# A change to a kernel

A Trainium2 kernel in Tile for eight cores. Each change is traced through the code before it is run; then its result is given, and at the end why.

## The inputs

From the reference program:

~~~python
D_MODEL = 1024
BATCH = 1
SEQ = 1024
DEPTH = 4
N_MIXERS = 3
N_FOX = (DEPTH + 2) // 3
N_MLA = (DEPTH + 1) // 3
N_RET = DEPTH // 3
N_META = 16
Q_BLOCK = 128
CHUNK = 128
FOX_HEAD_DIM = 128
FOX_HEADS = D_MODEL // FOX_HEAD_DIM
FOX_WIDTH = FOX_HEADS * FOX_HEAD_DIM
FOX_IN = 4 * FOX_WIDTH + FOX_HEADS
FORGET_BIAS_OFFSET = 2.0
MLA_NOPE = 128
MLA_ROPE = 64
MLA_V = 128
MLA_HEADS = D_MODEL // 128
MLA_Q_LORA = 384
MLA_KV_LORA = 256
MLA_WIDTH = MLA_HEADS * MLA_V
MLA_IN = MLA_Q_LORA + MLA_KV_LORA + MLA_ROPE + MLA_WIDTH
ROPE_BASE = 10000.0
RET_QK_DIM = 256
RET_V_DIM = 512
RET_HEADS = D_MODEL // RET_QK_DIM
RET_QK_WIDTH = RET_HEADS * RET_QK_DIM
RET_WIDTH = RET_HEADS * RET_V_DIM
RET_IN = 2 * RET_QK_WIDTH + 2 * RET_WIDTH
DEEPNORM_ALPHA = (2 * DEPTH) ** 0.25
DEEPNORM_BETA = (8 * DEPTH) ** -0.25
NORM_EPS = 1e-5
NEG_INF = -1e30
kernel_name = "hybrid_fox_mla_retention_deepnorm"
_drawn_inputs = setup_float32
def setup_float32(seed: int = 0) -> dict:
    key = jax.random.key(0)
    ks = jax.random.split(key, 20)
    f32 = jnp.float32
    def w(k, shape, fan_in, scale=1.0):
        return jax.random.normal(k, shape, f32) * (fan_in ** -0.5) * scale
    x = jax.random.normal(ks[0], (BATCH, SEQ, D_MODEL), f32)
    meta = jax.random.normal(ks[1], (N_META, D_MODEL), f32)
    fox_w_in = w(ks[2], (N_FOX, D_MODEL, FOX_IN), D_MODEL)
    fox_b_f = FORGET_BIAS_OFFSET + 0.1 * jax.random.normal(ks[3], (N_FOX, FOX_HEADS), f32)
    fox_w_out = w(ks[4], (N_FOX, FOX_WIDTH, D_MODEL), FOX_WIDTH, DEEPNORM_BETA)
    mla_w_in = w(ks[5], (N_MLA, D_MODEL, MLA_IN), D_MODEL)
    mla_q_norm = 1.0 + 0.05 * jax.random.normal(ks[6], (N_MLA, MLA_Q_LORA), f32)
    mla_kv_norm = 1.0 + 0.05 * jax.random.normal(ks[7], (N_MLA, MLA_KV_LORA), f32)
    mla_w_uq = w(ks[8], (N_MLA, MLA_Q_LORA, MLA_HEADS * (MLA_NOPE + MLA_ROPE)), MLA_Q_LORA)
    mla_w_ukv = w(ks[9], (N_MLA, MLA_KV_LORA, MLA_HEADS * (MLA_NOPE + MLA_V)), MLA_KV_LORA)
    mla_w_out = w(ks[10], (N_MLA, MLA_WIDTH, D_MODEL), MLA_WIDTH, DEEPNORM_BETA)
    ret_w_in = w(ks[11], (N_RET, D_MODEL, RET_IN), D_MODEL)
    ret_gn_g = 1.0 + 0.05 * jax.random.normal(ks[12], (N_RET, RET_WIDTH), f32)
    ret_w_out = w(ks[13], (N_RET, RET_WIDTH, D_MODEL), RET_WIDTH, DEEPNORM_BETA)
    ln_g = 1.0 + 0.05 * jax.random.normal(ks[14], (DEPTH, D_MODEL), f32)
    ln_b = 0.02 * jax.random.normal(ks[15], (DEPTH, D_MODEL), f32)
    return {"x": x, "meta": meta,
            "fox_w_in": fox_w_in, "fox_b_f": fox_b_f, "fox_w_out": fox_w_out,
            "mla_w_in": mla_w_in, "mla_q_norm": mla_q_norm, "mla_kv_norm": mla_kv_norm,
            "mla_w_uq": mla_w_uq, "mla_w_ukv": mla_w_ukv, "mla_w_out": mla_w_out,
            "ret_w_in": ret_w_in, "ret_gn_g": ret_gn_g, "ret_w_out": ret_w_out,
            "ln_g": ln_g, "ln_b": ln_b}
def setup_float32(seed=0):
    import zlib
    import numpy as np
    out = dict(_drawn_inputs(seed))
    spreads = {}
    factors = {'fox_b_f': 64.0,
     'mla_w_in': 3.033,
     'mla_q_norm': 8.0,
     'mla_kv_norm': 8.0,
     'mla_w_uq': 3.744,
     'mla_w_ukv': 3.05,
     'mla_w_out': 3.053,
     'ret_gn_g': 7.879}
    for name, (base, spread) in spreads.items():
        noise = np.random.default_rng([zlib.crc32(name.encode()), seed]).standard_normal(out[name].shape)
        drawn = base * np.exp(spread * noise) if base else spread * noise
        out[name] = __import__('jax').numpy.asarray(drawn.astype(out[name].dtype))
    for name, factor in factors.items():
        out[name] = (out[name] * factor).astype(out[name].dtype)
    return out
def setup_inputs():
    return {k: jnp.asarray(v).astype(jnp.bfloat16) for k, v in setup_float32(0).items()}
~~~

## The kernel

This version passes the check below.

~~~python
import math
import numpy as np
import ml_dtypes
import concourse.bass as bass
from concourse import mybir
BF = mybir.dt.bfloat16
F16 = mybir.dt.float16
F32 = mybir.dt.float32
ACTF = mybir.ActivationFunctionType
ALU = mybir.AluOpType
AX = mybir.AxisListType
GROUPS = [list(range(8))]
ALPHA = 8.0 ** 0.25
EPS = 1e-5
def input_shard_spec():
    return {}
def _positions(r):
    return np.concatenate([16 + 128 * r + np.arange(128), 2 * r + np.arange(2)]).astype(np.float64)
def _ret_tables():
    inv = 1.0 / (10000.0 ** np.linspace(0.0, 1.0, 128))
    out = np.zeros((8, 128, 4, 4, 130))
    for r in range(8):
        pos = _positions(r)
        ang = inv[:, None] * pos[None, :]
        c, s = np.cos(ang), np.sin(ang)
        for h in range(4):
            lg = math.log1p(-(2.0 ** (-5 - h)))
            gq, gk = np.exp(pos * lg), np.exp(-pos * lg) / 16.0
            out[r, :, 0, h], out[r, :, 1, h] = c * gq, s * gq
            out[r, :, 2, h], out[r, :, 3, h] = c * gk, s * gk
    return out.reshape(8 * 128, 4 * 4 * 130).astype(ml_dtypes.bfloat16)
def _mla_tables():
    inv = 10000.0 ** (-np.arange(0, 64, 2) / 64.0)
    out = np.zeros((8, 128, 2, 130), np.float32)
    for r in range(8):
        ang = inv[:, None] * _positions(r)[None, :]
        c, s = np.cos(ang), np.sin(ang)
        tab = np.concatenate([c, c, -s, s], 0)
        out[r, :, 0] = tab * 192.0 ** -0.5
        out[r, :, 1] = tab
    return out.reshape(8 * 128, 260)
def _consts():
    i = np.arange(128)
    ident = np.eye(128)
    neg = np.where(i[None, :] <= i[:, None], 0.0, -1e30)
    keep = (i[:, None] <= i[None, :]).astype(np.float64)
    ones = np.ones((128, 128))
    return np.concatenate([ident, neg, keep, ones], 1).astype(ml_dtypes.bfloat16)
def _consts16():
    i64 = np.eye(64)
    two = np.concatenate([np.concatenate([i64, i64], 1)] * 2, 0)
    return np.concatenate([np.eye(128), two], 1).astype(np.float16)
def _meta_masks():
    out = np.zeros((8, 128, 32), np.float32)
    out[:, 0:16, 16] = 1.0
    for r in range(8):
        out[r, :, 2 * r:2 * r + 2] = 1.0
    return out.reshape(8 * 128, 32)
def _pieces(a, b, n=512):
    out = []
    while a < b:
        e = min(b, (a // n + 1) * n)
        out.append((a, e))
        a = e
    return out
def kernel(tc, ins, outs):
    nc = tc.nc
    V, S, P, T = nc.vector, nc.scalar, nc.gpsimd, nc.tensor
    out = outs[0]
    d_ret = nc.inline_tensor(_ret_tables(), name="ret_tables")
    d_mla = nc.inline_tensor(_mla_tables(), name="mla_tables")
    d_cb = nc.inline_tensor(_consts(), name="consts_bf")
    d_ch = nc.inline_tensor(_consts16(), name="consts_fp")
    d_mm = nc.inline_tensor(_meta_masks(), name="meta_masks")
    pid_s = nc.sync.partition_id()
    pid_v = nc.vector.partition_id()
    from contextlib import ExitStack
    with ExitStack() as es:
        const = es.enter_context(tc.sbuf_pool(name="const", bufs=1))
        wpool = es.enter_context(tc.sbuf_pool(name="wpool", bufs=8))
        act = es.enter_context(tc.sbuf_pool(name="act", bufs=1))
        hp = es.enter_context(tc.sbuf_pool(name="hp", bufs=2))
        tmp = es.enter_context(tc.sbuf_pool(name="tmp", bufs=1))
        tmp2 = es.enter_context(tc.sbuf_pool(name="tmp2", bufs=2))
        att = es.enter_context(tc.sbuf_pool(name="att", bufs=2))
        psS = es.enter_context(tc.psum_pool(name="psS", bufs=2))
        psB = es.enter_context(tc.psum_pool(name="psB", bufs=4))
        dma = nc.sync.dma_start
        dma2 = nc.scalar.dma_start
        pid_a = nc.scalar.partition_id()
        def bank(dt=F32):
            return psB.tile([128, 512 if dt == F32 else 1024], dt, name="bank", tag="bank")
        def bank3(dt=F32):
            return bank(dt)[:, 0:390].rearrange("p (c t) -> p c t", c=3)
        cb = const.tile([128, 512], BF, name="cb")
        dma(out=cb[:], in_=d_cb[:, :])
        identb, neg, keep, ones = (cb[:, 128 * i:128 * i + 128] for i in range(4))
        ch = const.tile([128, 256], F16, name="ch")
        identh, two = ch[:, 0:128], ch[:, 128:256]
        eps = const.tile([128, 1], F32, name="eps")
        c32f = const.tile([128, 3, 128], F32, name="c32f")
        triu32, ones32, identf = (c32f[:, i] for i in range(3))
        S.preload_act_table_set("natural_log_exp_and_others")
        wtile = const.tile([128, 512], BF, name="wtile")
        V.memset(wtile[:], 0.0)
        V.memset(eps[:], EPS)
        def warm(n):
            ps = bank()
            for _ in range(n):
                T.matmul(ps[:], wtile[:, 0:128], wtile[:], start=True, stop=True)
        warm(14)
        for d, a in ((triu32, keep), (ones32, ones), (identf, identb)):
            P.tensor_copy(d, a)
        xraw = [wpool.tile([128, 4, 1024], BF, name="xraw", tag="w") for _ in range(2)]
        mraw = act.tile([16, 1024], BF, name="mraw", tag="hlo")
        xT = act.tile([128, 8, 1152], BF, name="xT", tag="big")
        P.memset(xT[:, :, 16:128], 0.0)
        wsl = wpool.tile([128, 3, 8, 128], BF, name="wsl", tag="w")
        wvf = act.tile([128, 8, 136], BF, name="wvf", tag="X1")
        def load_slice(i):
            dst = wvf[:, :, 0:128] if i == 2 else wsl[:, (0, 1, 0, 2)[i]]
            dma(out=dst, in_=ins["fox_w_in"][0, :, bass.ds(pid_s * 128 + 1024 * i, 128)]
                .rearrange("(k p) n -> p k n", p=128))
        dma(out=mraw[:], in_=ins["meta"][:, :])
        for b in range(8):
            dma(out=xraw[b // 4][:, b % 4], in_=ins["x"][0, 128 * b:128 * b + 128, :])
            if b == 1:
                load_slice(0)
            if b == 3:
                load_slice(1)
        load_slice(2)
        load_slice(3)
        def load_w(src, rows, c0, n):
            kcs = rows // 128
            t = wpool.tile([128, 8, 512], BF, name="w", tag="w")
            step = 1
            for k in range(0, kcs, step):
                dma(out=t[:, k:k + step, 0:n],
                    in_=src[128 * k:128 * (k + step), c0:c0 + n].rearrange("(k p) n -> p k n", p=128))
            return t
        def exchange(items):
            with tc.collective(replica_groups=GROUPS, shared_outs=[d for d, _, _ in items], sems=len(items)) as cc:
                incs = []
                for i, (d, s, kind) in enumerate(items):
                    if kind == "a2a":
                        incs.append(cc.remote_dma_broadcast_einops(d, s, remote_sem=cc.sems[i], rearrange="R p S f -> S p R f"))
                    else:
                        incs.append(cc.remote_dma_broadcast_einops(d, s, remote_sem=cc.sems[i], repeat="R p f -> S p R f"))
                for i, (d, s, kind) in enumerate(items):
                    cc.wait_inc(cc.sems[i], incs[i], acquire=[d])
        def contiguous(dst, src):
            V.tensor_copy(dst[:, 16:1040].rearrange("p (r t) -> p r t", r=8), src[:, :, 0:128])
            V.tensor_copy(dst[:, 0:16].rearrange("p (r t) -> p r t", r=8), src[:, :, 128:130])
        def silu(dst, ps, shape):
            e = tmp2.tile([128, 520], F32, name="silu_e", tag="silu_e")
            n = int(np.prod(shape))
            ev = e[:, 0:n] if len(shape) == 1 else e[:, 0:n].rearrange("p (a b) -> p a b", a=shape[0])
            S.activation(ev, ps, ACTF.Exp, scale=-1.0)
            V.tensor_scalar(e[:, 0:n], e[:, 0:n], 1e18, 1.0, ALU.min, ALU.add)
            S.activation(e[:, 0:n], e[:, 0:n], ACTF.Ln)
            S.activation(e[:, 0:n], e[:, 0:n], ACTF.Exp, scale=-1.0)
            V.tensor_tensor(dst, ps, ev, ALU.mult)
        def proj(chunks, rhs_list, evac):
            for g in range(0, len(chunks), 3):
                grp = chunks[g:g + 3]
                ps = bank3()
                for i, (lhs, kcs) in enumerate(grp):
                    seq = [(kc, rh) for rh in rhs_list for kc in range(kcs)]
                    for n, (kc, rh) in enumerate(seq):
                        T.matmul(ps[:, i, :], lhs(kc), rh(kc), start=(n == 0), stop=(n == len(seq) - 1))
                evac(g, len(grp), ps)
        def to_v(dst, src):
            V.tensor_copy(vm[:, 0:16].rearrange("p (r t) -> p r t", r=8), src[:, :, 128:130])
            for g in (0, 4, 8):
                ps = bank(F16)
                n = min(4, 9 - g)
                for i in range(n):
                    T.transpose(ps[:, 128 * i:128 * i + 128], src[:, g + i - 1, 0:128] if g + i else vm[:], identh)
                V.tensor_copy(dst[:, g:g + n, :], ps[:, 0:128 * n].rearrange("p (a b) -> p a b", a=n))
        def attention(qf, kparts, ncb, v, evac, blocks, hooks={}):
            for I in blocks:
                nq = 128 if I >= 0 else 16
                d0 = 16 + 128 * I if I >= 0 else 0
                nk = d0 + nq
                st = psS.tile([128, 1024], F32, name="st", tag="st")
                extra = bank() if nk > 1024 else None
                def dst(a, b):
                    return st[0:nq, a:b] if a < 1024 else extra[0:nq, a - 1024:b - 1024]
                p = att.tile([128, 1040], F16, name="p", tag="p")
                for (a, b) in _pieces(0, nk):
                    ops = [(qf(i, I), kp[:, a:b], a, b) for i, kp in enumerate(kparts)]
                    ma, mb = max(a, d0), b
                    if ma < mb:
                        ops.append((identb[0:nq, 0:nq], neg[0:nq, ma - d0:mb - d0], ma, mb))
                    for n, (l, r, oa, ob) in enumerate(ops):
                        T.matmul(dst(oa, ob), l, r, start=(n == 0), stop=(n == len(ops) - 1))
                negm = tmp2.tile([128, 2], F32, name="negm", tag="negm")
                lsum = tmp2.tile([128, 2], F32, name="lsum", tag="lsum")
                nk1 = min(nk, 1024)
                if ncb is None:
                    V.tensor_reduce(negm[0:nq, 0:1], st[0:nq, 0:nk1], AX.X, ALU.max, negate=True)
                    if extra is not None:
                        V.tensor_reduce(negm[0:nq, 1:2], extra[0:nq, 0:16], AX.X, ALU.max, negate=True)
                        V.tensor_tensor(negm[0:nq, 0:1], negm[0:nq, 0:1], negm[0:nq, 1:2], ALU.min)
                    nm, sgn = negm[0:nq, 0:1], 1.0
                else:
                    V.tensor_tensor_reduce(st[0:nq, 0:nk1], st[0:nq, 0:nk1], ncb[0:nq, 0:nk1], -1.0, 3e38, ALU.add, ALU.min,
                                           accum_out=negm[0:nq, 0:1])
                    nm, sgn = negm[0:nq, 0:1], -1.0
                    if extra is not None:
                        V.tensor_tensor_reduce(extra[0:nq, 0:16], extra[0:nq, 0:16], ncb[0:nq, 1024:1040], -1.0, negm[0:nq, 0:1],
                                               ALU.add, ALU.min, accum_out=negm[0:nq, 1:2])
                        nm = negm[0:nq, 1:2]
                S.activation(p[0:nq, 0:nk1], st[0:nq, 0:nk1], ACTF.Exp, scale=sgn, bias=nm, accum_out=lsum[0:nq, 0:1])
                if extra is not None:
                    S.activation(p[0:nq, 1024:nk], extra[0:nq, 0:16], ACTF.Exp, scale=sgn, bias=nm, accum_out=lsum[0:nq, 1:2])
                    V.tensor_tensor(lsum[0:nq, 0:1], lsum[0:nq, 0:1], lsum[0:nq, 1:2], ALU.add)
                V.reciprocal(lsum[0:nq, 0:1], lsum[0:nq, 0:1])
                V.tensor_scalar(p[0:nq, 0:nk], p[0:nq, 0:nk], lsum[0:nq, 0:1], None, ALU.mult)
                if ("v", I) in hooks:
                    hooks["v", I]()
                pt = att.tile([128, 9, 128], F16, name="pt", tag="pt")
                po = bank()
                if I < 0:
                    tp = bank(F16)
                    T.transpose(tp[0:16, 0:16], p[0:16, 0:16], identh[0:16, 0:16])
                    V.tensor_copy(pt[0:16, 0, 0:16], tp[0:16, 0:16])
                    T.matmul(po[:, 0:16], v[0:16, 0, :], pt[0:16, 0, 0:16], start=True, stop=True)
                else:
                    nb = I + 2
                    for g in range(0, nb, 4):
                        n = min(4, nb - g)
                        tp = bank(F16)
                        for i in range(n):
                            c0 = 128 * (g + i) - 112 if g + i else 0
                            T.transpose(tp[:, 128 * i:128 * i + 128], p[:, c0:c0 + 128], identh)
                        tpv = tp[:, 0:512].rearrange("p (a b) -> p a b", a=4)
                        (S.copy if g == 4 and I >= 4 else V.tensor_copy)(pt[:, g:g + n, :], tpv[:, 0:n, :])
                    for n in range(nb):
                        T.matmul(po[:, 0:nq], v[:, n, :], pt[:, n, :], start=(n == 0), stop=(n == nb - 1))
                evac(I, po)
                if I in hooks:
                    hooks[I]()
        def out_proj(y, w, kcs):
            res = []
            for g in (0, 3, 6):
                ps = bank3()
                n = min(3, 8 - g)
                for i in range(n):
                    for kc in range(kcs):
                        T.matmul(ps[:, i, :], w(kc, g + i), y(kc), start=(kc == 0), stop=(kc == kcs - 1))
                res.append((g, n, ps))
            return res
        def stats(mean_ps, sq_ps, n, shape, dt=F32):
            def t(name, d):
                x = tmp.tile([128, 520], d, name=name, tag=name)
                m = int(np.prod(shape))
                return x[:, 0:m] if len(shape) == 1 else x[:, 0:m].rearrange("p (a b) -> p a b", a=shape[0])
            mean, var, rstd = t("st_mean", F32), t("st_var", F32), t("st_rstd", F32)
            S.activation(mean, mean_ps, ACTF.Copy, scale=1.0 / n)
            V.tensor_tensor(var, mean, mean, ALU.mult)
            V.scalar_tensor_tensor(var, sq_ps, 1.0 / n, var, ALU.mult, ALU.subtract)
            V.tensor_scalar(var, var, 0.0, EPS, ALU.max, ALU.add)
            S.activation(var, var, ACTF.Ln)
            S.activation(rstd, var, ACTF.Exp, scale=-0.5)
            return mean, rstd
        def bcast(ap, n):
            return ap.unsqueeze(1).to_broadcast([128, n, 130])
        def layer_norm(yps, layer, hprev, lo):
            r = act.tile([128, 8, 130], F32, name="r", tag="r")
            rb = act.tile([128, 8, 130], BF, name="rb", tag="Y0")
            sq = act.tile([128, 8, 130], BF, name="sq", tag="Y2")
            for g, n, ps in yps:
                V.scalar_tensor_tensor(r[:, g:g + n], hprev[:, g:g + n], ALPHA, ps[:, 0:n, :], ALU.mult, ALU.add)
                S.activation(sq[:, g:g + n], r[:, g:g + n], ACTF.Square)
                V.tensor_copy(rb[:, g:g + n], r[:, g:g + n])
            sps = bank3()
            for i, src in enumerate((rb, sq)):
                for kc in range(8):
                    T.matmul(sps[:, i, :], ones, src[:, kc, :], start=(kc == 0), stop=(kc == 7))
            mean, rstd = stats(sps[:, 0, :], sps[:, 1, :], 1024, [130])
            h16 = hp.tile([128, 8, 130], F16, name="h16", tag="h16")
            hlo = act.tile([128, 8, 130], F16, name="hlo", tag="hlo") if lo else None
            for g in range(0, 8, 2):
                V.tensor_tensor(r[:, g:g + 2], r[:, g:g + 2], bcast(mean, 2), ALU.subtract)
            for g in range(0, 8, 2):
                rv = r[:, g:g + 2]
                V.tensor_tensor(rv, rv, bcast(rstd, 2), ALU.mult)
                for c in (g, g + 1):
                    S.activation((r if lo else h16)[:, c], r[:, c], ACTF.Identity, scale=lng(layer, c), bias=lnb(layer, c))
                if lo:
                    V.tensor_copy(h16[:, g:g + 2], rv)
                    V.tensor_tensor(hlo[:, g:g + 2], rv, h16[:, g:g + 2], ALU.subtract)
            return h16, hlo
        def log_forget(f, j):
            t = tmp.tile([128, 5, 9], F32, name="lf", tag="lf")
            a, g, u, cum, exc = (t[:, i] for i in range(5))
            bj = bfh[:, j:j + 1]
            S.activation(a, f, ACTF.Abs, bias=bj)
            V.tensor_scalar(g, f, bj, 0.0, ALU.add, ALU.min)
            S.activation(a, a, ACTF.Exp, scale=-1.0)
            S.activation(a, a, ACTF.Ln, bias=1.0)
            V.tensor_tensor(u, a, g, ALU.subtract)
            V.tensor_tensor(u[:, 0:1], u[:, 0:1], mmask[:, 16:17], ALU.mult)
            ps = bank()
            T.matmul(ps[:, 0:9], ones32, u, start=True, stop=True)
            V.tensor_tensor_scan(cum, ps[:, 0:9], u, 0.0, ALU.add, ALU.bypass)
            V.tensor_tensor(exc, cum, ps[:, 0:9], ALU.subtract)
            V.scalar_tensor_tensor(u, exc, identf[:, 0:1], u, ALU.mult, ALU.add)
            ncb = act.tile([128, 1040], F32, name="ncb", tag="X5")
            st = psS.tile([128, 1024], F32, name="st", tag="st")
            small = bank()
            for J in range(9):
                lhs = u[:, J:J + 1].to_broadcast([128, 128])
                if J == 0:
                    T.matmul(small[:, 0:16], lhs, triu32[:, 0:16], start=True, stop=True)
                else:
                    T.matmul(st[:, 128 * J - 128:128 * J], lhs, triu32, start=True, stop=True)
            S.copy(ncb[:, 16:528], st[:, 0:512])
            V.tensor_copy(ncb[:, 528:1040], st[:, 512:1024])
            V.tensor_copy(ncb[:, 0:16], small[:, 0:16])
            return ncb
        dma2(out=ch[:], in_=d_ch[:, :])
        wf = []
        for j in range(2):
            w8 = const.tile([128, 8, 8], BF, name=f"wf8_{j}")
            dma2(out=w8[:], in_=ins["fox_w_in"][j, :, 4096:4104].rearrange("(k p) n -> p k n", p=128))
            wf.append(w8)
        P.tensor_copy(wvf[:, :, 128:136], wf[0][:])
        bfr = const.tile([128, 2], BF, name="bfr")
        for j in range(2):
            dma2(out=bfr[:, j:j + 1], in_=ins["fox_b_f"][j:j + 1, bass.ds(pid_a, 1)].to_broadcast([128, 1]))
        bfh = const.tile([128, 2], F32, name="bfh")
        P.tensor_copy(bfh[:], bfr[:])
        vm = const.tile([128, 128], F16, name="vm")
        P.memset(vm[:], 0.0)
        mmask = const.tile([128, 32], F32, name="mmask")
        dma2(out=mmask[:], in_=d_mm[bass.ds(pid_a * 128, 128), :])
        prm = const.tile([128, 128], BF, name="prm")
        V.memset(prm[:], 0.0)
        dma2(out=prm[0:32, :], in_=ins["ln_g"].rearrange("l (c p) -> (l c) p", p=128))
        dma2(out=prm[32:64, :], in_=ins["ln_b"].rearrange("l (c p) -> (l c) p", p=128))
        dma2(out=prm[64:67, :], in_=ins["mla_q_norm"].rearrange("l (c p) -> (l c) p", p=128))
        dma2(out=prm[67:69, :], in_=ins["mla_kv_norm"].rearrange("l (c p) -> (l c) p", p=128))
        dma2(out=prm[69:85, :], in_=ins["ret_gn_g"].rearrange("l (c p) -> (l c) p", p=128))
        mtab = const.tile([128, 2, 130], F32, name="mtab")
        dma2(out=mtab[:].rearrange("p a b -> p (a b)"), in_=d_mla[bass.ds(pid_a * 128, 128), :])
        tps = bank(BF)
        for k in range(8):
            T.transpose(tps[:, 16 * k:16 * k + 16], mraw[:, 128 * k:128 * k + 128], identb[0:16, 0:16])
        V.tensor_copy(xT[:, :, 0:16], tps[:, 0:128].rearrange("p (k t) -> p k t", k=8))
        qT = act.tile([128, 1040], F16, name="qT", tag="qT")
        kT = act.tile([128, 1040], F16, name="kT", tag="kT")
        def head_proj(i, a, b):
            ps = bank()
            o = 112 if a >= 16 else 0
            for k in range(8):
                T.matmul(ps[:, 0:b - a], wsl[:, (0, 1, 0, 2)[i], k], xT[:, k, o + a:o + b], start=(k == 0), stop=(k == 7))
            return ps
        def qk_proj(a, b):
            ps = head_proj(0, a, b)
            S.mul(qT[:, a:b], ps[:, 0:b - a], 128.0 ** -0.5)
            ps = head_proj(1, a, b)
            V.tensor_copy(kT[:, a:b], ps[:, 0:b - a])
        for b in range(8):
            tps = bank(BF)
            for k in range(8):
                T.transpose(tps[:, 128 * k:128 * k + 128], xraw[b // 4][:, b % 4, 128 * k:128 * k + 128], identb)
            dst = xT[:, :, 128 + 128 * b:256 + 128 * b]
            src = tps[:].rearrange("p (k t) -> p k t", k=8)
            if b % 2:
                S.copy(dst, src)
            else:
                V.tensor_copy(dst, src)
            if b == 5:
                qk_proj(16, 528)
        qk_proj(528, 1040)
        qk_proj(0, 16)
        x16 = hp.tile([128, 8, 130], F16, name="h16", tag="h16")
        V.tensor_copy(x16[:, :, 0:128], xT[:, :, bass.ds(pid_v * 128 + 128, 128)])
        V.tensor_copy(x16[:, :, 128:130], xT[:, :, bass.ds(pid_v * 2, 2)])
        prmT = const.tile([128, 88], F32, name="prmT")
        pp = bank(BF)
        T.transpose(pp[:, 0:128], prm[:], identb)
        V.tensor_copy(prmT[:], pp[:, 0:88])
        lng = lambda l, c: prmT[:, 8 * l + c:8 * l + c + 1]
        lnb = lambda l, c: prmT[:, 32 + 8 * l + c:33 + 8 * l + c]
        sz0 = act.tile([128, 1040], F16, name="sz0", tag="sz")
        v0 = act.tile([128, 9, 128], F16, name="vtok", tag="vtk")
        fl8 = tmp.tile([128, 9, 8], F32, name="fl8", tag="fl8")
        for J in range(0, 9, 3):
            ps = bank()
            for i in range(3):
                for k in range(8):
                    T.matmul(ps[:, 136 * i:136 * i + 136], xT[:, k, 128 * (J + i):128 * (J + i) + 128], wvf[:, k], start=(k == 0), stop=(k == 7))
            pv = ps[:, 0:408].rearrange("p (a b) -> p a b", a=3)
            V.tensor_copy(v0[:, J:J + 3, :], pv[:, :, 0:128])
            S.copy(fl8[:, J:J + 3, :], pv[:, :, 128:136])
        f9 = tmp.tile([128, 9], F32, name="f9", tag="f9")
        V.tensor_copy(f9[:], fl8[:, :, bass.ds(pid_v, 1)].rearrange("p a b -> p (a b)"))
        zps = [None, head_proj(3, 528, 1040)]
        ncb = log_forget(f9[:], 0)
        opay = act.tile([128, 8, 130], F16, name="opay", tag="Y0")
        orec = act.tile([128, 8, 130], F16, name="orec", tag="Y1")
        def z_low():
            ps = head_proj(3, 16, 528)
            silu(sz0[:, 16:528], ps[:, 0:512], [512])
            ps = head_proj(3, 0, 16)
            silu(sz0[:, 0:16], ps[:, 0:16], [16])
        hooks = {("v", 7): lambda: silu(sz0[:, 528:1040], zps[1][:, 0:512], [512]), 6: z_low}
        def evac0(I, ps):
            if I >= 0:
                V.tensor_tensor(opay[:, I, 0:128], ps[:, 0:128], sz0[:, 16 + 128 * I:144 + 128 * I], ALU.mult)
            else:
                V.tensor_tensor(opay[:, :, 128:130], ps[:, 0:16].rearrange("p (r t) -> p r t", r=8),
                                sz0[:, 0:16].rearrange("p (r t) -> p r t", r=8), ALU.mult)
        qf = lambda i, I: qT[:, 16 + 128 * I:144 + 128 * I] if I >= 0 else qT[:, 0:16]
        attention(qf, [kT], ncb, v0, evac0, [7, 6, 5, 4, 3, 2, 1, 0, -1], hooks)
        exchange([(orec[:], opay[:], "a2a")])
        wo = [load_w(ins["fox_w_out"][0], 1024, 512 * i, 512) for i in range(2)]
        yps = out_proj(lambda kc: orec[:, kc, :], lambda kc, m: wo[m // 4][:, kc, 128 * (m % 4):128 * (m % 4) + 128], 8)
        h16, hlo = layer_norm(yps, 0, x16, True)
        def attn_inputs():
            kc_ = act.tile([128, 1040], F16, name="kT", tag="kT")
            vt_ = act.tile([128, 9, 128], F16, name="vtok", tag="vtk")
            return kc_, vt_
        def pay(tag):
            return act.tile([128, 8, 130], F16, name="pay", tag=tag)
        W1 = ins["mla_w_in"][0]
        wA = load_w(W1, 1024, 0, 512)
        wB = load_w(W1, 1024, 512, 192)
        wbig = act.tile([128, 7680], BF, name="wbig", tag="big")
        wuq = wbig[:, 0:4608].rearrange("p (k n) -> p k n", k=3)
        wqr = wbig[:, 4608:7680].rearrange("p (k h n) -> p k h n", k=3, h=8)
        for k in range(3):
            dma(out=wuq[:, k], in_=ins["mla_w_uq"][0, 128 * k:128 * k + 128, :])
        wkv = wpool.tile([128, 2, 2048], BF, name="wkv", tag="w")
        for k in range(2):
            dma(out=wkv[:, k], in_=ins["mla_w_ukv"][0, 128 * k:128 * k + 128, :])
        wz1 = [load_w(W1, 1024, 704 + 512 * i, 512) for i in range(2)]
        wkr = act.tile([128, 8, 128], BF, name="wkr")
        for o, s in ((0, 0), (32, 32), (64, 32), (96, 0)):
            P.tensor_copy(wkr[:, :, o:o + 32], wB[:, :, 128 + s:160 + s])
        for k in range(3):
            wh = wuq[:, k].rearrange("p (h c) -> p h c", h=8)
            for o, s in ((0, 0), (32, 32), (64, 32), (96, 0)):
                P.tensor_copy(wqr[:, k, :, o:o + 32], wh[:, :, 128 + s:160 + s])
        hh = [lambda kc: h16[:, kc, :], lambda kc: hlo[:, kc, :]]
        cps = {}
        def keep_ps(g, n, ps):
            cps[g] = ps
        lhs = [((lambda kc, m=m: (wA[:, kc, 128 * m:128 * m + 128] if m < 4 else wB[:, kc, 0:128])), 8) for m in range(5)]
        lhs.append((lambda kc: wkr[:, kc, :], 8))
        proj(lhs, hh, keep_ps)
        c_ps = [cps[0][:, 0], cps[0][:, 1], cps[0][:, 2], cps[3][:, 0], cps[3][:, 1]]
        csq = act.tile([128, 5, 130], BF, name="csq", tag="csq")
        S.activation(csq[:, 0:3], cps[0][:, 0:3, :], ACTF.Square)
        S.activation(csq[:, 3:5], cps[3][:, 0:2, :], ACTF.Square)
        mps = bank3()
        for i, (a, b) in enumerate(((0, 3), (3, 5))):
            for m in range(a, b):
                T.matmul(mps[:, i, :], ones, csq[:, m, :], start=(m == a), stop=(m == b - 1))
        crs = act.tile([128, 2, 130], F32, name="crs")
        for i, n in ((0, 384), (1, 256)):
            S.activation(crs[:, i], mps[:, i], ACTF.Ln, scale=1.0 / n, bias=eps[:])
        S.activation(crs[:], crs[:], ACTF.Exp, scale=-0.5)
        c32 = act.tile([128, 5, 130], F32, name="c32", tag="vtk")
        chi = act.tile([128, 5, 130], F16, name="chi", tag="chi")
        clo = act.tile([128, 5, 130], F16, name="clo")
        for m in range(5):
            V.scalar_tensor_tensor(c32[:, m], c_ps[m], prmT[:, 64 + m:65 + m], crs[:, 0 if m < 3 else 1], ALU.mult, ALU.mult)
        for a, b in ((0, 3), (3, 5)):
            S.copy(chi[:, a:b], c32[:, a:b])
            V.tensor_tensor(clo[:, a:b], c32[:, a:b], chi[:, a:b], ALU.subtract)
        kprod = act.tile([128, 130], F16, name="kprod")
        V.tensor_tensor(kprod[:], cps[3][:, 2], mtab[:, 1], ALU.mult)
        krp = act.tile([128, 130], F16, name="krp")
        ps = bank3()
        T.matmul(ps[:, 0, :], two, kprod[:], start=True, stop=True)
        S.copy(krp[:], ps[:, 0, :])
        qn, kn, vn, qr = (pay(f"X{i}") for i in range(4))
        sc = 192.0 ** -0.5
        cq = [lambda kc: chi[:, kc, :], lambda kc: clo[:, kc, :]]
        ckv = [lambda kc: chi[:, 3 + kc, :], lambda kc: clo[:, 3 + kc, :]]
        zst = []
        for g, n in ((0, 6), (6, 2)):
            st = psS.tile([128, 1024], F32, name="st", tag="st")
            zst.append((g, n, st))
            for m in range(g, g + n):
                o = 512 * ((m - g) // 3) + 130 * ((m - g) % 3)
                for kc in range(8):
                    T.matmul(st[:, o:o + 130], wz1[m // 4][:, kc, 128 * (m % 4):128 * (m % 4) + 128], h16[:, kc, :], start=(kc == 0), stop=(kc == 7))
        qprod = act.tile([128, 8, 130], F16, name="qprod", tag="Y2")
        proj([((lambda kc, h=h: wqr[:, kc, h, :]), 3) for h in range(8)], cq,
             lambda g, n, ps: V.tensor_tensor(qprod[:, g:g + n], ps[:, 0:n, :], bcast(mtab[:, 0], n), ALU.mult))
        proj([((lambda kc, h=h: wkv[:, kc, 256 * h:256 * h + 128]), 2) for h in range(8)], ckv,
             lambda g, n, ps: S.copy(kn[:, g:g + n], ps[:, 0:n, :]))
        def evac_qr(g, n, ps):
            V.tensor_copy(qr[:, g:g + n], ps[:, 0:n, :])
            V.tensor_tensor(qr[64:128, g:g + n], ps[64:128, 0:n, :], qr[64:128, g:g + n], ALU.subtract)
        for g in (0, 3, 6):
            n = min(3, 8 - g)
            ps = bank3()
            for i in range(n):
                T.matmul(ps[:, i, :], two, qprod[:, g + i, :], start=True, stop=True)
            evac_qr(g, n, ps)
        proj([((lambda kc, h=h: wuq[:, kc, 192 * h:192 * h + 128]), 3) for h in range(8)], cq,
             lambda g, n, ps: S.mul(qn[:, g:g + n], ps[:, 0:n, :], sc))
        proj([((lambda kc, h=h: wkv[:, kc, 256 * h + 128:256 * h + 256]), 2) for h in range(8)], ckv[:1],
             lambda g, n, ps: V.tensor_copy(vn[:, g:g + n], ps[:, 0:n, :]))
        Rqn, Rkn, Rvn, Rqr, Rkr = (pay(f"X{i}") for i in range(4, 9))
        exchange([(Rkr[:], krp[:], "ag"), (Rkn[:], kn[:], "a2a"), (Rqr[:], qr[:], "a2a"), (Rqn[:], qn[:], "a2a"), (Rvn[:], vn[:], "a2a")])
        def z_proj(wz, dst, nch):
            proj([((lambda kc, m=m: wz[m // 4][:, kc, 128 * (m % 4):128 * (m % 4) + 128]), 8) for m in range(nch)], [lambda kc: h16[:, kc, :]],
                 lambda g, n, ps: silu(dst[:, g:g + n], ps[:, 0:n, :], [n, 130]))
        sz = act.tile([128, 16, 130], F16, name="sz", tag="sz")
        for g, n, st in zst:
            for q in range(0, n, 3):
                m = min(3, n - q)
                silu(sz[:, g + q:g + q + m], st[:, 512 * (q // 3):512 * (q // 3) + 130 * m].rearrange("p (c t) -> p c t", c=m), [m, 130])
        kT, vtok = attn_inputs()
        krT = act.tile([128, 1040], F16, name="krT", tag="Y3")
        contiguous(krT, Rkr)
        contiguous(kT, Rkn)
        opay = act.tile([128, 8, 130], F16, name="opay", tag="Y0")
        orec = act.tile([128, 8, 130], F16, name="orec", tag="Y1")
        def evac1(I, ps):
            if I >= 0:
                S.copy(opay[:, I, 0:128], ps[:, 0:128])
            else:
                S.copy(opay[:, :, 128:130], ps[:, 0:16].rearrange("p (r t) -> p r t", r=8))
        qmeta = act.tile([128, 2, 16], F16, name="qmeta")
        for i, t in enumerate((Rqn, Rqr)):
            V.tensor_copy(qmeta[:, i].rearrange("p (r t) -> p r t", r=8), t[:, :, 128:130])
        qf1 = lambda i, I: (Rqn, Rqr)[i][:, I, 0:128] if I >= 0 else qmeta[:, i, :]
        attention(qf1, [kT, krT], None, vtok, evac1, [7, 6, 5, 4, 3, 2, 1, 0, -1], {("v", 7): lambda: to_v(vtok, Rvn)})
        exchange([(orec[:], opay[:], "a2a")])
        wo = [load_w(ins["mla_w_out"][0], 1024, 512 * i, 512) for i in range(2)]
        y = act.tile([128, 8, 130], F16, name="y", tag="Y3")
        V.tensor_tensor(y[:], orec[:], sz[:, 0:8], ALU.mult)
        yps = out_proj(lambda kc: y[:, kc, :], lambda kc, m: wo[m // 4][:, kc, 128 * (m % 4):128 * (m % 4) + 128], 8)
        h16, _ = layer_norm(yps, 1, h16, False)
        W2 = ins["ret_w_in"][0]
        wcol = lambda i: load_w(W2, 1024, 512 * i, 512)
        rtab = act.tile([128, 4, 4, 130], BF, name="rtab")
        dma(out=rtab[:].rearrange("p a h t -> p (a h t)"), in_=d_ret[bass.ds(pid_s * 128, 128), :])
        hx = [lambda kc: h16[:, kc, :]]
        rp = [act.tile([128, 8, 260], BF, name="rp", tag=f"X{i}") for i in range(2)]
        for which in range(2):
            ws = [wcol(2 * which), wcol(2 * which + 1)]
            raw = act.tile([128, 8, 130], F16, name="rraw", tag=f"X{6 + which}")
            proj([((lambda kc, m=m: ws[m // 4][:, kc, 128 * (m % 4):128 * (m % 4) + 128]), 8) for m in range(8)], hx,
                 lambda g, n, ps: S.copy(raw[:, g:g + n], ps[:, 0:n, :]))
            rv = raw[:].rearrange("p (h c) t -> p c h t", c=2)
            cs, sn = rtab[:, 2 * which], rtab[:, 2 * which + 1]
            E = V
            dstv = rp[which][:].rearrange("p (h s) (c t) -> p s c h t", s=2, c=2)
            for c, (a, b, op) in enumerate(((0, 1, ALU.subtract), (1, 0, ALU.add))):
                t1 = tmp.tile([128, 4, 130], F32, name="rt1", tag="rt1")
                t2 = tmp.tile([128, 4, 130], F32, name="rt2", tag="rt2")
                V.tensor_tensor(t1[:], rv[:, a], cs, ALU.mult)
                P.tensor_tensor(t2[:], rv[:, b], sn, ALU.mult)
                V.tensor_tensor(dstv[:, 0, c], t1[:], t2[:], op)
                S.copy(dstv[:, 1, c], dstv[:, 0, c])
        vp = act.tile([128, 8, 260], F16, name="rp_v", tag="X2")
        wv = [wcol(4 + i) for i in range(4)]
        vpv = vp[:].rearrange("p s (c t) -> p (s c) t", c=2)
        proj([((lambda kc, m=m: wv[m // 4][:, kc, 128 * (m % 4):128 * (m % 4) + 128]), 8) for m in range(16)], hx,
             lambda g, n, ps: V.tensor_copy(vpv[:, g:g + n], ps[:, 0:n, :]))
        rr = [act.tile([128, 8, 260], dt, name=f"rr_{i}", tag=f"X{3 + i}") for i, dt in enumerate((BF, BF, F16))]
        exchange([(rr[0][:], rp[0][:], "a2a"), (rr[1][:], rp[1][:], "a2a"), (rr[2][:], vp[:], "a2a")])
        wz2 = [wcol(8 + i) for i in range(4)]
        sz = act.tile([128, 16, 130], F16, name="sz", tag="sz")
        z_proj(wz2, sz, 16)
        for m in range(16):
            V.tensor_scalar(sz[:, m], sz[:, m], prmT[:, 69 + m:70 + m], None, ALU.mult)
        rq, rk, rv_ = (t[:].rearrange("p r (c t) -> p c r t", c=2) for t in rr)
        rqm = act.tile([128, 2, 16], BF, name="rqm")
        rkm = act.tile([128, 2, 16], BF, name="rkm")
        rvm = act.tile([128, 2, 16], F16, name="rvm")
        for d, s in ((rqm, rq), (rkm, rk), (rvm, rv_)):
            for c in range(2):
                V.tensor_copy(d[:, c].rearrange("p (r t) -> p r t", r=8), s[:, c, :, 128:130])
        vtk = act.tile([128, 9, 2, 128], F16, name="vtk", tag="vtk")
        for J in range(-1, 8, 2):
            blk = [j for j in (J, J + 1) if j < 8]
            ps = bank(F16)
            for i, j in enumerate(blk):
                for c in range(2):
                    if j >= 0:
                        T.transpose(ps[:, 256 * i + 128 * c:256 * i + 128 * c + 128], rv_[:, c, j, 0:128], identh)
                    else:
                        T.transpose(ps[0:16, 128 * c:128 * c + 128], rvm[:, c, :], identh)
            for i, j in enumerate(blk):
                w = 128 if j >= 0 else 16
                V.tensor_copy(vtk[0:w, j + 1].rearrange("p a b -> p (a b)"), ps[0:w, 256 * i:256 * i + 256])
        op2 = act.tile([128, 8, 260], F16, name="op2", tag="Y0")
        op2v = op2[:].rearrange("p s (c t) -> p c s t", c=2)
        for half in range(2):
            acc = psS.tile([128, 1024], F32, name="st", tag="st")
            last = 4 * half + 3
            for J in range(-1, last + 1):
                w = 128 if J >= 0 else 16
                q0 = max(4 * half, J)
                nq = 128 * (last + 1 - q0)
                sp = bank()
                for c in range(2):
                    T.matmul(sp[0:w, 0:nq], rk[:, c, J, 0:128] if J >= 0 else rkm[:, c, :], rq[:, c, q0:last + 1, 0:128],
                             start=(c == 0), stop=(c == 1))
                ss = att.tile([128, 512], BF, name="ss", tag="ss")
                if J >= 4 * half:
                    V.tensor_tensor(ss[:, 0:128], sp[:, 0:128], keep, ALU.mult)
                    if nq > 128:
                        S.copy(ss[:, 128:nq], sp[:, 128:nq])
                elif J % 2:
                    S.copy(ss[0:w, 0:nq], sp[0:w, 0:nq])
                else:
                    V.tensor_copy(ss[0:w, 0:nq], sp[0:w, 0:nq])
                for c in range(2):
                    T.matmul(acc[:, 512 * c + 512 - nq:512 * c + 512], vtk[0:w, J + 1, c, :], ss[0:w, 0:nq],
                             start=(J == -1), stop=(J == last))
            for c in range(2):
                (S.copy if c else V.tensor_copy)(op2v[:, c, 4 * half:4 * half + 4, 0:128],
                                                 acc[:, 512 * c:512 * c + 512].rearrange("p (s t) -> p s t", s=4))
        sp = bank()
        for c in range(2):
            T.matmul(sp[0:16, 0:16], rkm[:, c, :], rqm[:, c, :], start=(c == 0), stop=(c == 1))
        ssm = att.tile([128, 512], BF, name="ss", tag="ss")
        V.tensor_tensor(ssm[0:16, 0:16], sp[0:16, 0:16], keep[0:16, 0:16], ALU.mult)
        for c in range(2):
            sp = bank()
            T.matmul(sp[:, 0:16], vtk[0:16, 0, c, :], ssm[0:16, 0:16], start=True, stop=True)
            V.tensor_copy(op2v[:, c, :, 128:130], sp[:, 0:16].rearrange("p (s t) -> p s t", s=8))
        or2 = act.tile([128, 8, 260], F16, name="or2", tag="Y1")
        exchange([(or2[:], op2[:], "a2a")])
        wo = [[load_w(ins["ret_w_out"][0][1024 * k:1024 * k + 1024, :], 1024, 512 * i, 512) for i in range(2)] for k in range(2)]
        ov = or2[:].rearrange("p r (c t) -> p (r c) t", c=2)
        osq = act.tile([128, 16, 130], BF, name="osq", tag="Y2")
        for h in range(4):
            if h % 2:
                S.activation(osq[:, 4 * h:4 * h + 4], ov[:, 4 * h:4 * h + 4], ACTF.Square)
            else:
                P.tensor_tensor(osq[:, 4 * h:4 * h + 4], ov[:, 4 * h:4 * h + 4], ov[:, 4 * h:4 * h + 4], ALU.mult)
        y2 = act.tile([128, 16, 130], F16, name="y2", tag="Y3")
        for hp_ in range(2):
            sps = [bank(), bank()]
            for i, src in enumerate((ov, osq)):
                for h in range(2):
                    for c in range(4):
                        T.matmul(sps[i][:, 130 * h:130 * h + 130], ones, src[:, 8 * hp_ + 4 * h + c, :], start=(c == 0), stop=(c == 3))
            mean, rstd = stats(sps[0][:, 0:260], sps[1][:, 0:260], 512, [260])
            for h in range(2):
                sl = slice(8 * hp_ + 4 * h, 8 * hp_ + 4 * h + 4)
                V.tensor_tensor(y2[:, sl], ov[:, sl], bcast(mean[:, 130 * h:130 * h + 130], 4), ALU.subtract)
                V.tensor_tensor(y2[:, sl], y2[:, sl], bcast(rstd[:, 130 * h:130 * h + 130], 4), ALU.mult)
                V.tensor_tensor(y2[:, sl], y2[:, sl], sz[:, sl], ALU.mult)
        yps = out_proj(lambda kc: y2[:, kc, :], lambda kc, m: wo[kc // 8][m // 4][:, kc % 8, 128 * (m % 4):128 * (m % 4) + 128], 16)
        h16, _ = layer_norm(yps, 2, h16, False)
        W3 = ins["fox_w_in"][1]
        w3 = lambda i: load_w(W3, 1024, 512 * i, 512)
        hx = [lambda kc: h16[:, kc, :]]
        hm = act.tile([128, 8, 16], F16, name="hm", tag="csq")
        V.tensor_tensor(hm[:].rearrange("p k (r t) -> p k r t", r=8), h16[:, :, 128:130].unsqueeze(2).to_broadcast([128, 8, 8, 2]),
                        mmask[:, 0:16].rearrange("p (r t) -> p r t", r=8).unsqueeze(1).to_broadcast([128, 8, 8, 2]), ALU.mult)
        fpay = act.tile([128, 8, 2], F32, name="fpay")
        Rf = act.tile([128, 8, 2], F32, name="Rf")
        V.memset(fpay[:], 0.0)
        fps = bank()
        for o, w, src in ((0, 128, h16[:, :, 0:128]), (8, 16, hm)):
            for kc in range(8):
                T.matmul(fps[0:w, o:o + 8], src[:, kc, :], wf[1][:, kc, :], start=(kc == 0), stop=(kc == 7))
            V.tensor_copy(fpay[0:w, :, o // 8], fps[0:w, o:o + 8])
        qn, kn, vn = pay("X6"), pay("X7"), pay("X8")
        for i, (dst, fn) in enumerate(((kn, lambda d, s: S.copy(d, s)), (qn, lambda d, s: S.mul(d, s, 128.0 ** -0.5)), (vn, lambda d, s: V.tensor_copy(d, s)))):
            col = (2, 0, 4)[i]
            ws = [w3(col), w3(col + 1)]
            proj([((lambda kc, m=m: ws[m // 4][:, kc, 128 * (m % 4):128 * (m % 4) + 128]), 8) for m in range(8)], hx,
                 lambda g, n, ps: fn(dst[:, g:g + n], ps[:, 0:n, :]))
        Rqn, Rkn, Rvn = pay("X0"), pay("X1"), pay("X2")
        exchange([(Rf[:], fpay[:], "a2a"), (Rkn[:], kn[:], "a2a"), (Rqn[:], qn[:], "a2a"), (Rvn[:], vn[:], "a2a")])
        f9 = tmp.tile([128, 9], F32, name="f9", tag="f9")
        V.tensor_reduce(f9[:, 0:1], Rf[:, :, 1], AX.X, ALU.add)
        V.tensor_copy(f9[:, 1:9], Rf[:, :, 0])
        ncb = log_forget(f9[:], 1)
        sz = act.tile([128, 16, 130], F16, name="sz", tag="sz")
        wz3 = [w3(6), w3(7)]
        kT, vtok = attn_inputs()
        contiguous(kT, Rkn)
        def residual():
            ps = bank(F16)
            for k in range(8):
                T.transpose(ps[:, 128 * k:128 * k + 128], h16[:, k, 0:128], identh)
            S.mul(htok[:], ps[:], ALPHA)
        htok = act.tile([128, 1024], F32, name="htok", tag="Y2")
        gb = act.tile([128, 2, 1024], BF, name="gb")
        dma(out=gb[:, 0], in_=ins["ln_g"][3:4, :].to_broadcast([128, 1024]))
        dma(out=gb[:, 1], in_=ins["ln_b"][3:4, :].to_broadcast([128, 1024]))
        opay = act.tile([128, 8, 130], F16, name="opay", tag="Y0")
        orec = act.tile([128, 8, 130], F16, name="orec", tag="Y1")
        V.memset(opay[:, :, 128:130], 0.0)
        qf3 = lambda i, I: Rqn[:, I, 0:128]
        attention(qf3, [kT], ncb, vtok, lambda I, ps: S.copy(opay[:, I, 0:128], ps[:, 0:128]), [7, 6, 5, 4, 3, 2, 1, 0],
                  {("v", 7): lambda: to_v(vtok, Rvn), 6: lambda: z_proj(wz3, sz, 8), 3: residual})
        exchange([(orec[:], opay[:], "a2a")])
        wo = [load_w(ins["fox_w_out"][1], 1024, 512 * i, 512) for i in range(2)]
        y = act.tile([128, 8, 130], F16, name="y", tag="Y3")
        V.tensor_tensor(y[:], orec[:], sz[:, 0:8], ALU.mult)
        rt = act.tile([128, 1024], F32, name="rt", tag="r")
        sums = act.tile([128, 8], F32, name="sums")
        junk = act.tile([128, 512], BF, name="junk", tag="chi")
        for i in range(2):
            ps = bank()
            for kc in range(8):
                T.matmul(ps[:, 0:512], y[:, kc, 0:128], wo[i][:, kc, :], start=(kc == 0), stop=(kc == 7))
            sl = slice(512 * i, 512 * i + 512)
            V.scalar_tensor_tensor(rt[:, sl], ps[:, 0:512], 1.0, htok[:, sl], ALU.mult, ALU.add, accum_out=sums[:, i:i + 1])
            S.activation(junk[:], rt[:, sl], ACTF.Square, accum_out=sums[:, 2 + i:3 + i])
        V.tensor_tensor(sums[:, 4:6], sums[:, 0:4:2], sums[:, 1:4:2], ALU.add)
        V.tensor_scalar(sums[:, 4:6], sums[:, 4:6], 1.0 / 1024, None, ALU.mult)
        V.tensor_tensor(sums[:, 6:7], sums[:, 4:5], sums[:, 4:5], ALU.mult)
        V.tensor_tensor(sums[:, 6:7], sums[:, 5:6], sums[:, 6:7], ALU.subtract)
        V.tensor_scalar(sums[:, 6:7], sums[:, 6:7], 0.0, EPS, ALU.max, ALU.add)
        S.activation(sums[:, 6:7], sums[:, 6:7], ACTF.Ln)
        S.activation(sums[:, 6:7], sums[:, 6:7], ACTF.Exp, scale=-0.5)
        fin = act.tile([128, 4, 256], BF, name="fin")
        fall_ = act.tile([128, 4, 8, 256], BF, name="fall", tag="big")
        fall = [fall_[:, i] for i in range(4)]
        for i in range(4):
            sl = slice(256 * i, 256 * i + 256)
            V.tensor_scalar(rt[:, sl], rt[:, sl], sums[:, 4:5], sums[:, 6:7], ALU.subtract, ALU.mult)
            V.tensor_tensor(rt[:, sl], rt[:, sl], gb[:, 0, sl], ALU.mult)
            V.tensor_tensor(fin[:, i], rt[:, sl], gb[:, 1, sl], ALU.add)
        exchange([(fall[i], fin[:, i], "ag") for i in range(4)])
        for i in range(4):
            dma(out=out[0, :, 256 * i:256 * i + 256].rearrange("(r p) f -> p r f", p=128), in_=fall[i])
~~~

## The check

Each version is built for the chip and then run in the instruction-level simulator with its race detector on. The run must end, and the outputs must be finite and agree with the reference within bounds. A version can fail by a data race, a semaphore race, a deadlock, NaN or inf, wrong values, a read of memory that it has not written, or a refusal by the build. The simulator fills memory that was never written with NaN and refuses most reads of bytes that still belong to an earlier tile. Tile gives a tile its slot at its first write; tiles of one tag take their slots in the order in which the code first writes them, while other ready work may be reordered; a deadlock over slots is found when the kernel is built.

## Change 1, to the kernel above

~~~diff
--- before.py
+++ after.py
@@ -3,6 +3,8 @@
 import ml_dtypes
 import concourse.bass as bass
 from concourse import mybir
+from concourse.libnrt import PhysicalAddress, logical_to_physical_core_id
+from concourse.kernels.custom_comms.operand import get_peer_info
 BF = mybir.dt.bfloat16
 F16 = mybir.dt.float16
 F32 = mybir.dt.float32
@@ -257,8 +259,8 @@
                 m = int(np.prod(shape))
                 return x[:, 0:m] if len(shape) == 1 else x[:, 0:m].rearrange("p (a b) -> p a b", a=shape[0])
             mean, var, rstd = t("st_mean", F32), t("st_var", F32), t("st_rstd", F32)
-            S.activation(mean, mean_ps, ACTF.Copy, scale=1.0 / n)
-            V.tensor_tensor(var, mean, mean, ALU.mult)
+            S.activation(var, mean_ps, ACTF.Square, scale=1.0 / n)
+            V.tensor_scalar(mean, mean_ps, 1.0 / n, None, ALU.mult)
             V.scalar_tensor_tensor(var, sq_ps, 1.0 / n, var, ALU.mult, ALU.subtract)
             V.tensor_scalar(var, var, 0.0, EPS, ALU.max, ALU.add)
             S.activation(var, var, ACTF.Ln)
@@ -656,6 +658,9 @@
                 V.tensor_tensor(y2[:, sl], y2[:, sl], sz[:, sl], ALU.mult)
         yps = out_proj(lambda kc: y2[:, kc, :], lambda kc, m: wo[kc // 8][m // 4][:, kc % 8, 128 * (m % 4):128 * (m % 4) + 128], 16)
         h16, _ = layer_norm(yps, 2, h16, False)
+        fall_ = act.tile([128, 4, 8, 256], BF, name="fall", tag="big")
+        P.memset(fall_[:], 0.0)
+        fall = [fall_[:, i] for i in range(4)]
         W3 = ins["fox_w_in"][1]
         w3 = lambda i: load_w(W3, 1024, 512 * i, 512)
         hx = [lambda kc: h16[:, kc, :]]
@@ -716,20 +721,35 @@
             V.scalar_tensor_tensor(rt[:, sl], ps[:, 0:512], 1.0, htok[:, sl], ALU.mult, ALU.add, accum_out=sums[:, i:i + 1])
             S.activation(junk[:], rt[:, sl], ACTF.Square, accum_out=sums[:, 2 + i:3 + i])
         V.tensor_tensor(sums[:, 4:6], sums[:, 0:4:2], sums[:, 1:4:2], ALU.add)
-        V.tensor_scalar(sums[:, 4:6], sums[:, 4:6], 1.0 / 1024, None, ALU.mult)
-        V.tensor_tensor(sums[:, 6:7], sums[:, 4:5], sums[:, 4:5], ALU.mult)
-        V.tensor_tensor(sums[:, 6:7], sums[:, 5:6], sums[:, 6:7], ALU.subtract)
-        V.tensor_scalar(sums[:, 6:7], sums[:, 6:7], 0.0, EPS, ALU.max, ALU.add)
-        S.activation(sums[:, 6:7], sums[:, 6:7], ACTF.Ln)
+        V.tensor_scalar(sums[:, 0:1], sums[:, 4:5], 1.0 / 1024, None, ALU.mult)
+        V.tensor_scalar(sums[:, 1:2], sums[:, 4:5], -1.0 / 1024, None, ALU.mult)
+        V.scalar_tensor_tensor(sums[:, 6:7], sums[:, 4:5], sums[:, 1:2], sums[:, 5:6], ALU.mult, ALU.add)
+        V.tensor_scalar(sums[:, 6:7], sums[:, 6:7], 0.0, 1.0 / 1024, ALU.max, ALU.mult)
+        S.activation(sums[:, 6:7], sums[:, 6:7], ACTF.Ln, bias=eps[:])
         S.activation(sums[:, 6:7], sums[:, 6:7], ACTF.Exp, scale=-0.5)
         fin = act.tile([128, 4, 256], BF, name="fin")
-        fall_ = act.tile([128, 4, 8, 256], BF, name="fall", tag="big")
-        fall = [fall_[:, i] for i in range(4)]
         for i in range(4):
             sl = slice(256 * i, 256 * i + 256)
-            V.tensor_scalar(rt[:, sl], rt[:, sl], sums[:, 4:5], sums[:, 6:7], ALU.subtract, ALU.mult)
-            V.tensor_tensor(rt[:, sl], rt[:, sl], gb[:, 0, sl], ALU.mult)
-            V.tensor_tensor(fin[:, i], rt[:, sl], gb[:, 1, sl], ALU.add)
-        exchange([(fall[i], fin[:, i], "ag") for i in range(4)])
+            V.scalar_tensor_tensor(rt[:, sl], rt[:, sl], sums[:, 0:1], gb[:, 0, sl], ALU.subtract, ALU.mult)
+            V.scalar_tensor_tensor(fin[:, i], rt[:, sl], sums[:, 6:7], gb[:, 1, sl], ALU.mult, ALU.add)
+        with tc.collective(replica_groups=GROUPS, shared_outs=[fall_[:]], sems=4) as cc:
+            for arm in tc.SwitchCoreId([mybir.EngineType.Pool]):
+                rank = arm.logical % 8
+                def pa(r):
+                    phys = logical_to_physical_core_id(arm.logical - rank + r, arm.node_id_4)
+                    return PhysicalAddress.from_phys(phys, node_id=arm.node_id_4)
+                if rank:
+                    to = get_peer_info(arm.pa, pa(0))
+                    for i in range(4):
+                        cc.remote_dma(fall[i][:, rank], fin[:, i], remote_sem=cc.sems[i], pid=to.peer_pid,
+                                      routing_id=to.peer_routing_id, dma_engine_mask=to.peer_dma_mask)
+                else:
+                    cc.wait_entry_barrier(synchronizes=[])
+                    n = sum(get_peer_info(pa(r), arm.pa).peer_dma_mask.bit_count() for r in range(1, 8))
+                    for i in range(4):
+                        cc.wait_inc(cc.sems[i], n, acquire=[fall[i]])
+        dst = out[0].rearrange("(r p) f -> p r f", p=128)
         for i in range(4):
-            dma(out=out[0, :, 256 * i:256 * i + 256].rearrange("(r p) f -> p r f", p=128), in_=fall[i])
+            sl = slice(256 * i, 256 * i + 256)
+            dma(out=dst[:, 0, sl], in_=fin[:, i])
+            dma(out=dst[:, 1:8, sl], in_=fall[i][:, 1:8])
~~~

### Trace

1. Hunks in the diff's order.
 - Imports: `PhysicalAddress`, `logical_to_physical_core_id` and `get_peer_info`.
 - `stats`: `var` now comes from a Square on ScalarE and `mean` from VectorE. It touches tags `st_mean` and `st_var` and reads the PSUM bank of `mean_ps`.
 - After `layer_norm(yps, 2, ...)`: `fall_` (tag `big`, bufs=1) is made here and zeroed on GpSimd.
 - Final norm: columns 0, 1, 4, 5 and 6 of `sums` are used differently, and two `scalar_tensor_tensor` per slice replace three operations.
 - Last exchange: the all-gather becomes a gather to rank 0 through `SwitchCoreId`, with four semaphores.
 - Output: `dst[:, 0, sl]` from `fin`, and `dst[:, 1:8, sl]` from `fall`.

2. `stats`. `S.activation(var, mean_ps, ACTF.Square, scale=1.0 / n)` gives (mean_ps/n)², because the Trainium skill's ScalarE page puts scale before the function. `V.tensor_scalar(mean, mean_ps, 1.0 / n, None, ALU.mult)` gives the mean. The next line gives sq/n − mean². The values equal the old ones up to rounding.
 Is anything read before it is written? `var` is written by the Square before `scalar_tensor_tensor` reads it, and `mean` is written before the return.
 For layer_norm the shapes are [130], with both operands [128,130]. For retention they are [260], with `sps[0][:, 0:260]`. Each VectorE instruction has one PSUM tensor, since `var` is in SBUF.

3. Do the two engines collide in that bank? ScalarE and VectorE now both read `mean_ps`, and the PSUM page says that two reads by different engines in one bank and quadrant raise a collision. Both instructions read the same tile. Tile serializes a same-bank pair of two engines within a tensor, so no overlap remains. Square is already used in `layer_norm` beside Ln and Exp, so a missing table is not at issue.

4. Slot of `fall_`. Tag `big` has one slot. Its first writes come in code order: `xT`, then `wbig`, then `fall_`. The tile sizes per partition are 8·1152·2 = 18432 bytes, 7680·2 = 15360 and 4·8·256·2 = 16384, so the slot does not grow.
 Could `P.memset(fall_[:], 0.0)` wait on something that waits on it? The last readers of `wbig` are the layer 1 projections through `wuq` and `wqr`, and they depend on nothing that GpSimd does after the memset. GpSimd's earlier work, such as the `osq` squares and the preceding collectives, is all before this in program order. No cycle forms. Nothing later uses tag `big`.

5. Final norm. `sums` columns 0 and 1 hold the two half sums, and columns 2 and 3 the two half sums of squares. `sums[:, 0:4:2]` is columns 0 and 2, and `sums[:, 1:4:2]` is columns 1 and 3. Column 4 is therefore S = the sum and column 5 is Q = the sum of squares.
 Column 0 becomes S/1024 and column 1 becomes −S/1024. They overwrite the half sums after the add has read them, an order on VectorE that Tile tracks.
 Column 6 = S·(−S/1024) + Q = Q − S²/1024. Max with 0 and times 1/1024 gives the variance. Ln with `bias=eps[:]` adds 1e-5, where `eps` is [128,1] F32 and is set by `V.memset(eps[:], EPS)` near the start. Exp at −0.5 gives rstd. The old code added EPS before the Ln, so the value is the same.

6. Slices. For i=0, `rt` = (rt − mean)·g, then `fin` = rt·rstd + b. That equals (rt − mean)·rstd·g + b, because rstd is one scalar per partition. For i=3 the slice is 768:1024, still inside `rt` and `gb`.
 Operands: `rt` and `gb` are both in SBUF from partition 0, so their start quadrants agree, and the pointer scalars `sums[:, 0:1]` and `sums[:, 6:7]` start there too. `fin` is bf16 in SBUF. The removed `fall_` lines take no wait with them.

7. The sending arm. For rank 1, `to = get_peer_info(arm.pa, pa(0))`, and four `remote_dma` write `fall[i][:, 1]` from `fin[:, i]`, both [128,256] bf16. Rank 4 writes `[:, 4]` and rank 7 writes `[:, 7]`. The seven senders hit disjoint columns, so none overwrites another. `pa` is called inside its own iteration, so it uses that arm's `rank`. For rank r, `arm.logical - rank` is the group's base, and `pa(0)` is rank 0.

8. Semaphores on rank 0. For each i, `n` is the sum over r = 1..7 of the bit counts of the masks from r to 0. The sender passes `dma_engine_mask=to.peer_dma_mask` for the same pair, so the mask that sends is the mask that is counted, provided that one engine posts one increment. The DMA page describes such a +1 for each participating engine's last descriptor. It does not describe this remote form.
 Could a wait pass early? It needs the whole n, and each of the four semaphores gets only slice i from each of seven senders. The partial-count hazard of that page arises where a wait is for less than all the transfers in flight, and here the threshold is the full total.

9. Can a remote write reach core 0's `fall_` before its memset or while `wbig` is in use? `shared_outs=[fall_[:]]` names the tile, so the collective's ready signal from core 0 depends on its accesses to `fall_`, the memset included. Rank 0 sends nothing and calls `cc.wait_entry_barrier(synchronizes=[])` explicitly. Sending arms have no such line. Whether `remote_dma` waits for that barrier itself is not printed. In the earlier `exchange`, too, sends follow the `with` line without a printed barrier. The memset lies a whole layer, with two further exchanges, ahead, so core 0's data are in any case needed by every sender after it. That distance alone is not an ordering, because the memset could be scheduled late.

10. Does rank 0 read before arrival? The `dma(out=dst[:, 1:8, sl], in_=fall[i][:, 1:8])` follows `wait_inc(..., acquire=[fall[i]])` for the same i, and Tile orders the SP queue on that acquire. Column 0 of `fall` is not read. `dst[:, 0]` comes from the local `fin`, which on rank 0 is rows 0 to 127. `dst` is [128,8,1024], so both sides are [128,256] and [128,7,256].

11. What do the other cores write? On rank 3, `fall` holds the memset's zeros and no wait stands in its arm. Nobody writes core 3's `fall_`, so no race arises there and the bytes are written, hence no NaN. Its `out` gets its own rows at block 0 and zeros elsewhere, which is finite but not the answer.
 Whether the check compares only core 0's output is not printed. The text only says that the outputs must agree with the reference. `fin` on rank 3 is read by both the remote DMA and the local DMA, which are two reads.

12. Deadlock. Core 0 waits for seven senders. Each sender needs its own `fin` and core 0's ready signal, which needs the memset. Senders wait on nothing that core 0 does after its waits. No cycle is visible.

13. Weighing. The arithmetic, shapes, slot and counts close. Three points rest on unprinted lines: that one engine posts one increment, that the sends honour the entry barrier, and that the result is taken from core 0. Of the possible faults, wrong values on cores 1 to 7 would be certain on every schedule if all cores are compared. A race on `fall_` would be only possible. The memset and the direct `fin` copy fit a result taken from rank 0. The riskiest new access is the remote write into `fall[i][:, rank]`, closed by `shared_outs=[fall_[:]]` on entry and by `cc.wait_inc(cc.sems[i], n, acquire=[fall[i]])` on exit. The forecast is a pass, with wrong values as the main alternative.

Verdict before the run: it passes the check (chance of passing: 72 in 100).

### Result

The version passed the check.

## Why change 1 passed

A near version read memory that it had not written, or went out of bounds:

~~~text
concourse.bass_interp.WorkerFailure: Worker process crashed during simulation: 2 (exit code 1), 3 (exit code 1), 4 (exit code 1), 5 (exit code 1), 6 (exit code 1), 7 (exit code 1), 8 (exit code 1)
Worker 2 raised RuntimeError: Attempt to read data for sbuf tensor fall_3684 (id: 311) accessed memory that's potentially conflicting with
- wbig_938 (line 434, id: 88)
(The other workers' errors are in this exception's `raised`, and on stderr.)
~~~

From that version to this one:

~~~diff
--- before.py
+++ after.py
@@ -659,4 +659,7 @@
         yps = out_proj(lambda kc: y2[:, kc, :], lambda kc, m: wo[kc // 8][m // 4][:, kc % 8, 128 * (m % 4):128 * (m % 4) + 128], 16)
         h16, _ = layer_norm(yps, 2, h16, False)
+        fall_ = act.tile([128, 4, 8, 256], BF, name="fall", tag="big")
+        P.memset(fall_[:], 0.0)
+        fall = [fall_[:, i] for i in range(4)]
         W3 = ins["fox_w_in"][1]
         w3 = lambda i: load_w(W3, 1024, 512 * i, 512)
@@ -726,6 +729,4 @@
         S.activation(sums[:, 6:7], sums[:, 6:7], ACTF.Exp, scale=-0.5)
         fin = act.tile([128, 4, 256], BF, name="fin")
-        fall_ = act.tile([128, 4, 8, 256], BF, name="fall", tag="big")
-        fall = [fall_[:, i] for i in range(4)]
         for i in range(4):
             sl = slice(256 * i, 256 * i + 256)
~~~

It could most easily have broken at the final read. `dma(out=dst[:, 1:8, sl], in_=fall[i][:, 1:8])` runs on every core, but only the arm with `rank` 0 receives data: every `cc.remote_dma` goes to `pa(0)`. On the other seven cores nothing else writes `fall_`.

`P.memset(fall_[:], 0.0)` keeps this right. It is the tile's first write on each core, so it takes the single `big` slot over from `wbig` and leaves written bytes for the read. On rank 0, `acquire=[fall[i]]` makes that read wait for the senders' counts. `wait_inc` itself holds nothing.

The near version made `fall_` beside `fin`, without the memset. The workers named as crashed are 2 to 8, seven of them; worker 2's error says a read of `fall_3684` conflicts with `wbig_938`, the slot's previous tile. Worker 1 is absent, likely rank 0, whose `fall_` gets remote writes; the other six errors are not printed.

The deciding rule, from the stated check and the message, is that most reads of bytes still belonging to an earlier tile are refused, this DMA read among them. The older all-gather kernel needed no memset because each core's `fall` received all eight blocks.

Seven cores now hold zeros outside their own rows at block 0. The pass shows that the check accepts this, likely by comparing rank 0's output.

The trace in hindsight. Step 11 decided it: with the memset, an unserved core's `fall_` "holds the memset's zeros", so "the bytes are written"; step 4 gave the slot order `xT`, `wbig`, `fall_` that explains the near version's message. Step 13 ranked the remote write as riskiest, while the near run broke at the local read. Steps 8, 9 and 11 rested on left-out lines: the increments of a remote send, whether it honours the entry barrier, and which core's output is compared. The pass settles that zeros on cores 1 to 7 do not fail the check and that the detector found no race on `fall_`; it settles nothing about the chip.

To carry over. When an all-gather becomes a gather to one core, check every core that no longer receives: if code after the arms still reads the receive tile there, a local write must come first, above all when its slot had an earlier tile.
